# A change to a kernel

A Trainium2 kernel in Tile. Each change is traced through the code before it is run; then its result is given, and at the end why.

## The inputs

From the reference program:

~~~python
D_MODEL = 1024
BATCH = 1
SEQ = 256
DEPTH = 2
SSM_WIDTH = D_MODEL // 4
SSM_GROUP = 16
SSM_GROUPS = SSM_WIDTH // SSM_GROUP
SSM_STATE = 64
HEAD_DIM = 64
DSA_HEADS = (3 * D_MODEL // 8) // HEAD_DIM
DSA_WIDTH = DSA_HEADS * HEAD_DIM
DSA_LATENT = 2 * HEAD_DIM
IDX_HEADS = 4
IDX_DIM = 64
TOPK_MAX = 256
FOX_HEADS = (3 * D_MODEL // 8) // HEAD_DIM
FOX_WIDTH = FOX_HEADS * HEAD_DIM
REL_BUCKETS = 32
REL_MAX_EXACT = 16
REL_MAX_DIST = 128
FFN_HIDDEN = 2816
BLOCK_Q = 128
EPS = 1e-6
NEG = -1e30
IN_SPLITS = (SSM_WIDTH, DSA_WIDTH, DSA_LATENT, IDX_HEADS * IDX_DIM, IDX_DIM, IDX_HEADS,
             FOX_WIDTH, FOX_WIDTH, FOX_WIDTH, FOX_HEADS, D_MODEL, D_MODEL, D_MODEL)
IN_WIDTH = sum(IN_SPLITS)
kernel_name = 'hybrid_s5_dsa_fox_gated_block'
~~~

The reference program's inputs, by name, type and shape:

~~~text
x: float32 [1, 256, 1024]
ffn1_norm: float32 [2, 1024]
ffn1_w_gate: float32 [2, 1024, 2816]
ffn1_w_up: float32 [2, 1024, 2816]
ffn1_w_down: float32 [2, 2816, 1024]
mix_norm: float32 [2, 1024]
w_in: float32 [2, 1024, 5322]
ssm_lambda_re: float32 [2, 16, 64]
ssm_lambda_im: float32 [2, 16, 64]
ssm_log_dt: float32 [2, 16]
ssm_b_re: float32 [2, 16, 64, 16]
ssm_b_im: float32 [2, 16, 64, 16]
ssm_c_re: float32 [2, 16, 16, 64]
ssm_c_im: float32 [2, 16, 16, 64]
ssm_d: float32 [2, 256]
ssm_w_glu: float32 [2, 256, 512]
dsa_kv_norm: float32 [2, 128]
dsa_w_uk: float32 [2, 128, 64]
dsa_w_uv: float32 [2, 128, 64]
rel_bias: float32 [32, 6]
fox_b_f: float32 [2, 6]
w_branch_ssm: float32 [2, 256, 1024]
w_branch_dsa: float32 [2, 384, 1024]
w_branch_fox: float32 [2, 384, 1024]
w_out: float32 [2, 1024, 1024]
ffn2_norm: float32 [2, 1024]
ffn2_w_gate: float32 [2, 1024, 2816]
ffn2_w_up: float32 [2, 1024, 2816]
ffn2_w_down: float32 [2, 2816, 1024]
final_norm: float32 [1024]
~~~

## The kernel

This version passes the check below. Parts that the changes do not touch are left out, as marked.

~~~python
import math
from contextlib import ExitStack
import numpy as np
import concourse.bass as bass
import concourse.tile as tile
from concourse import mybir
F32 = mybir.dt.float32
F32R = mybir.dt.float32r
I32 = mybir.dt.int32
AF = mybir.ActivationFunctionType
OP = mybir.AluOpType
AX = mybir.AxisListType
PSUM = bass.MemoryType.PSUM
DRAM = bass.MemoryType.DRAM
P = 128
T = 256
D = 1024
KT = D // P
F = 2816
FK = F // P
L = 2
H = 6
HD = 64
TOPK = 64
NEG = -1e30
EPS = 1e-6
MAGIC = 12582912.0
U0, QB0, X0, QC0, V0, G0 = 0, 256, 640, 1092, 1860, 2250
CKV, QI, KI, WI, XW = 0, 128, 384, 448, 452
FC, VW = 384, 390
C_FFN1, C_MIX, C_FFN2, C_KV, C_D, C_LRE, C_LIM, C_DT, C_N = 0, 16, 32, 48, 50, 66, 82, 98, 114
SB, CH, NB = 4, 32, T // 4
ORDER = [("gate", "dsa", 0), ("gate", "dsa", 1), ("gate", "fox", 0), ("gate", "fox", 1), ("gate", "ssm", 0),
         ("branch", "dsa", 0), ("branch", "fox", 0), ("gate", "ssm", 1),
         ("glu", "ssm", 0), ("branch", "dsa", 1), ("branch", "ssm", 0), ("branch", "fox", 1), ("branch", "ssm", 1)]
GATE = {"ssm": 0, "dsa": 1, "fox": 2}
BRANCH_K = {"ssm": 2, "dsa": 3, "fox": 3}
WARM = 9
RAW_BUFS = 4
HI_AHEAD, LO_AHEAD = 4, 3
HI_FORCE, LO_FORCE = 2, 1
LATENCY, SAME = 0.2, 0.13
TICK, BACKLOG, PREP, EAGER = 1.5, 1.25, 0.0, -0.5
FEED, PACE = 0.3, 25.0
LAST = 8
T_BANKS = 4
def f_chunks():
    return [(c, min(512, F - c)) for c in range(0, F, 512)]
def plan(a):
    units = []
    def add(w, k0, nk, c0, n):
        k = k0
        while k < k0 + nk:
            m = min(2 if len(units) > 1 else 1, k0 + nk - k)
            units.append((w[k * P:(k + m) * P, c0:c0 + n].rearrange("(k p) c -> p k c", p=P), m, n))
            k += m
    def ffn(l, which):
        wg, wu, wd = (a[f"{which}_w_{n}"][l] for n in ("gate", "up", "down"))
        for i, (c0, n) in enumerate(f_chunks()):
            order = [(wg, 0), (wu, 0), (wg, 4), (wu, 4)] if i == 0 else [(wg, 0), (wg, 4), (wu, 0), (wu, 4)]
            for w, k0 in order:
                add(w, k0, 4, c0, n)
        for d in range(2):
            for k0 in range(0, FK, 4):
                add(wd, k0, min(4, FK - k0), d * 512, 512)
    def mix(l):
        w = a["w_in"][l]
        for k0 in (0, 4):
            add(w, k0, 4, X0, XW)
            add(w, k0, 4, U0, 256)
        for c0, n in ((V0, VW), (QC0, 512), (QC0 + 512, 256), (QB0, 384)):
            for k0 in (0, 4):
                add(w, k0, 4, c0, n)
        for kind, name, d in ORDER:
            if kind == "gate":
                for k0 in (0, 4):
                    add(w, k0, 4, G0 + GATE[name] * D + d * 512, 512)
            elif kind == "glu":
                add(a["ssm_w_glu"][l], 0, 2, 0, 512)
            else:
                add(a[f"w_branch_{name}"][l], 0, BRANCH_K[name], d * 512, 512)
        for k0 in (0, 4):
            for d in range(2):
                add(a["w_out"][l], k0, 4, d * 512, 512)
    for l in range(L):
        ffn(l, "ffn1")
        mix(l)
        ffn(l, "ffn2")
    return units
class Clock:
    def __init__(self):
        self.t = dict.fromkeys(("pe", "dve", "act", "pool", "dma"), 0.0)
        self.done = {}
        self.held = {"dve": [], "pool": []}
    def ready(self, ap, eng=None):
        t, by = self.done.get(ap.tensor.name, (0.0, eng))
        return t + (SAME if by == eng else LATENCY)
    def put(self, eng, cost, outs, ins, shared=False):
        start = max([self.t[eng]] + [self.ready(x, eng) for x in ins])
        if shared:
            for a, b in self.held["pool" if eng == "dve" else "dve"]:
                if a <= start < b:
                    start = b
            self.held[eng] = self.held[eng][-8:] + [(start, start + cost)]
        self.t[eng] = start + cost
        for x in outs:
            done = start + cost + (1.8 if eng == "dma" else 0)
            self.done[x.tensor.name] = max(self.done.get(x.tensor.name, (0.0, eng)), (done, eng))
    def after(self, eng, t):
        self.t[eng] = max(self.t[eng], t)
    def late(self, eng, cost, out, src):
        self.t[eng] += 1.0
        self.done[out.tensor.name] = max(self.t[eng], self.ready(src)) + cost + 3.0, "dma"
    @staticmethod
    def cost(eng, op, out, aps, kw):
        n = 1
        for d in out.shape[1:]:
            n *= d
        if eng == "pe":
            if op == "transpose":
                return 0.107
            if aps[1].dtype == F32:
                return (1 if aps[1].shape[0] > HD else 0.5) * (0.01 + max(n, out.shape[0]) / 600)
            return 0.0135 + max(n / 2400, out.shape[0] / 1200)
        scalars = sum(x.shape[1:] == (1,) or list(x.shape[1:]) == [1] for x in aps[2:])
        if eng == "act":
            return 0.2 + n / 1205 + 0.03 * scalars
        if eng == "pool":
            return 0.16 + n * (2.2e-3 if op == "tensor_tensor" else 3.4e-3 if scalars else 0.8e-3 if op == "memset" else 2e-3)
        if op == "tensor_tensor_reduce":
            scalars = 0
        if op in ("max", "match_replace"):
            n = max(x.shape[-1] for x in aps)
        if op == "tensor_tensor_scan":
            return 0.155 + n * 2e-3
        fast = op in ("tensor_scalar", "tensor_copy", "memset") and not any("ps_" in x.tensor.name for x in aps) and n > 128
        return 0.155 + n * (0.52e-3 if fast else 1.04e-3) + (0.06 * scalars if n > 16 else 0)
    @staticmethod
    def shared(eng, op, aps):
        if eng == "pool":
            return op != "memset"
        ins = [x for x in aps[1:] if "ps_" not in x.tensor.name and x.shape[1:] != (1,) and list(x.shape[1:]) != [1]]
        fast = op in ("tensor_scalar", "tensor_copy") and len(ins) == len(aps) - 1 and "ps_" not in aps[0].tensor.name
        return eng == "dve" and (fast or len(ins) > 1)
class Engine:
    def __init__(self, eng, name, clock):
        self.eng, self.name, self.clock = eng, name, clock
    def __getattr__(self, op):
        f = getattr(self.eng, op)
        def call(*args, **kw):
            aps = [x for x in list(args) + list(kw.values()) if isinstance(x, bass.AP)]
            if op == "dma_start":
# ... lines 153 to 155 left out
                if self.name == "sp":
                    self.clock.put("dma", n / 360e3, aps[:1], aps[1:])
                else:
                    self.clock.late(self.name, n / 360e3, aps[0], aps[1])
            elif aps:
                outs = aps[:1] + [x for k, x in kw.items() if k == "accum_out"]
                if op == "tensor_tensor_reduce":
                    outs.append(aps[-1])
                self.clock.put(self.name, Clock.cost(self.name, op, aps[0], aps, kw), outs, aps[1:],
                               Clock.shared(self.name, op, aps))
            return f(*args, **kw)
        return call
class Engines:
    def __init__(self, nc, clock):
        self.tensor = Engine(nc.tensor, "pe", clock)
        self.vector = Engine(nc.vector, "dve", clock)
        self.scalar = Engine(nc.scalar, "act", clock)
        self.gpsimd = Engine(nc.gpsimd, "pool", clock)
        self.sync = Engine(nc.sync, "sp", clock)
BANK = "bank"
class Trunk:
    def __init__(self, ctx, tc, a, out):
        self.clock = Clock()
        self.tc, self.nc, self.a, self.out = tc, Engines(tc.nc, self.clock), a, out
        self.ctx = ctx
        nc = self.nc
        pool = lambda **kw: ctx.enter_context(tc.tile_pool(**kw))
        self.const = pool(name="const", bufs=1, side="right")
        self.rawp = pool(name="raw", bufs=RAW_BUFS, side="right")
        self.small = pool(name="small", bufs=2, side="right")
        self.hpool = pool(name="h", bufs=1, side="left")
        self.piecep = pool(name="piece", bufs=1, side="left")
        self.accp = pool(name="acc", bufs=4, space=PSUM)
        self.tp = pool(name="tps", bufs=T_BANKS, space=PSUM)
        self.dram = pool(name="scratch", bufs=2, space=DRAM)
        self.tlive, self.tcount = {}, 0
        self.bg, self.wait, self.rank, self.due, self.backlog = [], {}, {}, {}, {}
        self.units = plan(a)
        self.raw, self.split_tiles, self.freed = {}, {}, {}
        self.n_dma = self.n_hi = self.n_lo = self.n_used = 0
    def bank_free(self, n=1):
        return all(self.tcount - T_BANKS + k not in self.tlive for k in range(n))
    def talloc(self):
        i = self.tcount
        assert self.bank_free(), "a scratch bank is still held"
        self.tcount += 1
        t = self.tp.tile([P, 512], F32, tag="t", name="ps_t")
        self.tlive[i] = t
        return i, t
    def bank(self):
        yield BANK
        return self.talloc()
    def banks(self):
        yield lambda: self.bank_free(2)
        return self.talloc(), self.talloc()
    def tfree(self, i):
        del self.tlive[i]
    def spawn(self, gen, rank=0, backlog=BACKLOG):
        self.rank[gen] = rank
        self.wait[gen] = None
        self.due[gen], self.backlog[gen] = math.inf, backlog
        self.bg.append(gen)
        return gen
    def urgency(self, g):
        return self.rank[g] if self.clock.t["pe"] < self.due[g] else 0
    def step(self, g):
        self.now = g
        try:
            self.wait[g] = next(g)
        except StopIteration:
            self.bg.remove(g)
    def blocked(self, g):
        w = self.wait[g]
        if w is BANK:
            return not self.bank_free()
        return not w() if callable(w) else w in self.bg
    def when(self, g):
        w = self.wait[g]
        return self.clock.ready(w) if isinstance(w, bass.AP) else 0.0
    def feed(self):
        now, ready = self.clock.t["pe"] + FEED, self.clock.ready
        while self.n_hi < min(self.n_used + HI_AHEAD, self.n_dma) and ready(self.raw[self.n_hi]) <= now:
            self.feed_hi(self.n_hi + 1)
        while self.n_lo < min(self.n_used + LO_AHEAD, self.n_hi) and ready(self.split_tiles[self.n_lo]) <= now:
            self.feed_lo(self.n_lo + 1)
    def tick(self):
        t = self.clock.t
        now = t["pe"]
        while t["pe"] < now + TICK:
            self.feed()
            for g in sorted(self.bg, key=self.urgency):
                if not self.blocked(g) and self.when(g) <= t["pe"] + EAGER and max(t["dve"], t["act"]) <= now + self.backlog[g]:
                    self.step(g)
                    break
            else:
                return
    def finish(self, *gens):
        while any(g in self.bg for g in gens):
            left = [g for g in gens if g in self.bg and not self.blocked(g)]
            left += [g for g in self.bg if g not in gens and not self.blocked(g)]
            assert left, "no generator can go on"
            self.step(min(left, key=lambda g: (g not in gens, self.when(g))))
    def feed_dma(self, upto):
        while self.n_dma < min(upto, len(self.units)):
            ap, nk, n = self.units[self.n_dma]
            t = self.rawp.tile([P, 2, 512], F32, tag="raw", name="raw")
            self.clock.after("dma", self.freed.get(self.n_dma - RAW_BUFS, 0.0))
            self.nc.sync.dma_start(t[:, :nk, :n], ap)
            self.raw[self.n_dma] = t
            self.n_dma += 1
    def feed_hi(self, upto):
        while self.n_hi < min(upto, len(self.units)):
            i = self.n_hi
            _, nk, n = self.units[i]
            self.feed_dma(i + 1)
            hi = self.piecep.tile([P, 2, 512], F32R, tag="hi", name="hi", bufs=HI_AHEAD + 1)
            self.nc.scalar.activation(hi[:, :nk, :n], self.raw[i][:, :nk, :n], AF.Copy)
            self.split_tiles[i] = hi
            self.n_hi += 1
    def feed_lo(self, upto):
        nc = self.nc
        while self.n_lo < min(upto, len(self.units)):
            i = self.n_lo
            _, nk, n = self.units[i]
            self.feed_hi(i + 1)
            src, hi = self.raw.pop(i)[:, :nk, :n], self.split_tiles[i]
            lo = self.piecep.tile([P, 2, 512], F32R, tag="lo", name="lo", bufs=LO_AHEAD + 1)
            nc.vector.tensor_tensor(lo[:, :nk, :n], src, hi[:, :nk, :n].bitcast(F32), op=OP.subtract)
            self.split_tiles[i] = (hi, lo)
            self.freed[i] = self.clock.ready(lo)
            self.n_lo += 1
            self.feed_dma(i + 1 + RAW_BUFS)
    def weights(self, nk, n):
        done = 0
        while done < nk:
            i = self.n_used
            _, m, w = self.units[i]
            assert w == n and done + m <= nk
            self.n_used += 1
            self.feed_lo(i + 1 + LO_FORCE)
            self.feed_hi(i + 1 + HI_FORCE)
            hi, lo = self.split_tiles.pop(i)
            for j in range(m):
                yield done + j, hi[:, j, :n], lo[:, j, :n]
                self.tick()
            done += m
    def acc(self, n=2):
        return [self.accp.tile([P, 512], F32, tag="acc", name="ps_acc") for _ in range(n)]
    def mm_tok(self, ps, xs, k0, nk, n, first, last):
        mm = self.nc.tensor.matmul
        for k, hi, lo in self.weights(nk, n):
            k += k0
            xh, xl = xs(k)
            for t in range(2):
                c = slice(t * P, t * P + P)
                mm(ps[t][:, :n], xh[:, c], hi, start=k == first, stop=False)
                mm(ps[t][:, :n], xh[:, c], lo, start=False, stop=False)
                mm(ps[t][:, :n], xl[:, c], hi, start=False, stop=k == last)
                if t == 0:
                    self.tick()
    def mm_col(self, ps, xs, k0, nk, n, first, last):
        mm = self.nc.tensor.matmul
        for k, hi, lo in self.weights(nk, n):
            k += k0
            xh, xl = xs(k)
            for i in range(n // P):
                c = slice(i * P, i * P + P)
                o = ps[i // 2][:, (i % 2) * T:(i % 2) * T + T]
                mm(o, hi[:, c], xh, start=k == first and i % 2 == 0, stop=False, skip_group_check=True)
                mm(o, hi[:, c], xl, start=False, stop=False, skip_group_check=True)
                mm(o, lo[:, c], xh, start=False, stop=k == last, skip_group_check=True)
                if i == 1:
                    self.tick()
    def hx(self, k):
        hi, lo = self.hT[k // 4]
        return hi[:, k % 4], lo[:, k % 4]
    def ts(self, o, i, s1, s2=None, op0=OP.mult, op1=None, eng=None):
        eng = eng or self.nc.vector
        if op1 is None:
            eng.tensor_scalar(o, i, s1, None, op0=op0)
        else:
            eng.tensor_scalar(o, i, s1, s2, op0=op0, op1=op1)
    def scale_rows(self, o, i, s):
        if self.clock.t["act"] < self.clock.t["dve"]:
            self.nc.scalar.activation(o, i, AF.Copy, scale=s)
        else:
            self.ts(o, i, s)
    def copy(self, o, i):
        if self.clock.t["act"] < self.clock.t["dve"]:
            self.nc.scalar.activation(o, i, AF.Copy)
        else:
            self.nc.vector.tensor_copy(o, i)
    def rsqrt(self, y, v):
        w = v.shape[1]
        m = self.small.tile([P, 2], F32, tag="rsqm", name="rsqm")[:, :w]
        t = self.small.tile([P, 2], F32, tag="rsqt", name="rsqt")[:, :w]
        self.ts(y.bitcast(I32), v.bitcast(I32), -0.5, 1597463007.0, OP.mult, OP.add)
        self.ts(m, v, -0.5)
        c = [slice(i, i + 1) for i in range(w)]
        for n in range(3):
            for i in c:
                self.ts(t[:, i], y[:, i], y[:, i], m[:, i], OP.mult, OP.mult)
            for i in c:
                self.ts(y[:, i], t[:, i], 1.5, y[:, i], OP.add, OP.mult)
    def poly(self, q, z, coefs, slow=False):
        self.ts(q, z, coefs[0])
        for i, c in enumerate(coefs[1:]):
            if slow or i % 3 == 2:
                yield q if slow else None
            self.nc.vector.scalar_tensor_tensor(q, q, float(c), z, op0=OP.add, op1=OP.mult)
# ... lines 366 to 404 left out
    def squares(self, src, ch, ss, ts=(0, 1)):
        for t in ts:
            j = self.small.tile([P, 512], F32, tag="junk", name="junk", bufs=1)
            self.nc.scalar.activation(j, src[:, t, ch * 512:ch * 512 + 512], AF.Square, accum_out=ss[:, t, ch:ch + 1])
        if ch == 0:
            self.ts(ss[:, :, 0], ss[:, :, 0], 1.0 / D, EPS, OP.mult, OP.add)
    def rstd_of(self, ss):
        v = self.small.tile([P, 2], F32, tag="var", name="var")
        r = self.small.tile([P, 2], F32, tag="rstd", name="rstd")
        self.nc.vector.scalar_tensor_tensor(v, ss[:, :, 1], 1.0 / D, ss[:, :, 0], op0=OP.mult, op1=OP.add)
        self.rsqrt(r, v)
        return r
    def norm_T(self, src, gcol, hT):
        nc = self.nc
        hi, lo = hT
# ... lines 420 to 441 left out
    def new_hT(self, ch):
        return tuple(self.hpool.tile([P, 4, T], F32R, tag=f"h{ch}{n}", name=f"h{ch}{n}") for n in "hl")
# ... lines 444 to 459 left out
    def last_chunk(self, ps, xs):
        nc, x, y = self.nc, self.x, self.y
        mm = nc.tensor.matmul
        tiles = list(self.weights(LAST, 512))
# ... lines 464 to 473 left out
        for t in range(2):
# ... lines 475 to 477 left out
            v = self.small.tile([P, 2], F32, tag="var", name="var")[:, :1]
            r = self.small.tile([P, 2], F32, tag="rstd", name="rstd")[:, :1]
# ... lines 480 to 485 left out
    def new_ss(self):
        self.ss = self.small.tile([P, 2, 2], F32, tag="ss", name="ss")
        self.nexthT = [None, None]
    def ffn(self, nxt):
# ... lines 490 to 493 left out
        with tc.tile_pool(name="ffn", bufs=1, side="left") as pool:
            ath = pool.tile([P, FK, T], F32R, name="ath")
            atl = pool.tile([P, FK, T], F32R, name="atl")
            rstd = None
            pend = None
            def up_T(act, k0, nk):
                yield act
                for b in range(0, nk, 2):
# ... lines 502 to 512 left out
            for ci, (c0, n) in enumerate(f_chunks()):
# ... lines 514 to 529 left out
                s = pool.tile([P, 2, 512], F32, tag="s", name="s")
                act = pool.tile([P, 2, 512], F32, tag="act", name="act", bufs=2)
# ... lines 532 to 539 left out
                for t in range(2):
                    nc.vector.scalar_tensor_tensor(act[:, t, :n], pu[t][:, :n], rstd[:, t:t + 1], s[:, t, :n],
                                                   op0=OP.mult, op1=OP.mult)
                if pend:
                    self.finish(pend)
                pend = self.spawn(up_T(act, c0 // P, n // P), -1)
            ax = lambda k: (ath[:, k], atl[:, k])
            gens = []
            for d in range(2):
                ps = self.acc()
                last = nxt is None and d == 1
                for k0 in range(0, FK - LAST if last else FK, 2):
                    if d == 0 and k0 + 2 > FK - 2:
                        self.finish(pend)
                    self.mm_tok(ps, ax, k0, 2, 512, 0, FK - 1)
# ... lines 555 to 559 left out
    def mix(self, l, nxt):
# ... lines 561 to 565 left out
        with tc.tile_pool(name="mix", bufs=1, side="left") as pool:
            self.mp = pool
            self.wuk = pool.tile([P, P], F32, name="wuk")
            self.wuv = pool.tile([P, HD], F32, name="wuv")
            self.bf = pool.tile([P, H], F32, name="bf")
# ... lines 571 to 581 left out
            rhalf = pool.tile([P, 2], F32, name="rhalf")
            self.ts(rhalf, rstd, 0.5)
            diag = pool.tile([P, 2, P], F32, tag="kd", name="diag")
# ... lines 585 to 589 left out
            rb = pool.tile([P, 2, 384], F32, tag="bm", name="rb")
            rb, rb8 = rb[:, 0, :T], rb[:, 1, :T]
            nc.vector.tensor_copy(rb, ps[:, :T])
            self.ts(rb8, rb, 0.125)
            self.tfree(i)
            xs = pool.tile([P, 2, XW], F32, tag="bl1", name="xs")
            for t in range(2):
                nc.scalar.activation(xs[:, t], px[t][:, :XW], AF.Copy, scale=rstd[:, t:t + 1])
            self.mm_col(pu, self.hx, 4, 4, 256, 0, 7)
            uT = pool.tile([P, 2, T], F32, tag="t1", name="uT")
            self.scaled(uT, [pu[0]], rb, 2)
            self.rows_read = self.qk_read = False
            gen_x = self.spawn(self.indexer(l, xs), 2)
            gen_s = self.spawn(self.ssm(l, uT), 4)
            vs = pool.tile([P, 2, VW], F32, name="vs")
            pv = self.acc()
            for k0 in (0, 4):
                self.mm_tok(pv, self.hx, k0, 4, VW, 0, 7)
            for t in range(2):
                nc.scalar.activation(vs[:, t], pv[t][:, :VW], AF.Copy, scale=rstd[:, t:t + 1])
            gen_g = self.spawn(self.forget(l, vs), 1)
            qcT = pool.tile([P, 3, T], F32, name="qcT")
            kcT = pool.tile([P, 3, T], F32, name="kcT")
            pq = self.acc()
            for k0 in (0, 4):
                self.mm_col(pq, self.hx, k0, 4, 512, 0, 7)
            pk = self.acc(1)
            self.scaled(qcT[:, 0:2], pq[:1], rb8, 2)
            nc.vector.tensor_tensor(qcT[:, 2], pq[1][:, :T], rb8, op=OP.mult)
            nc.vector.tensor_tensor(kcT[:, 0], pq[1][:, T:], rb, op=OP.mult)
            for k0 in (0, 4):
                self.mm_col(pk, self.hx, k0, 4, 256, 0, 7)
            self.scaled(kcT[:, 1:3], pk, rb, 2)
            gen_f = self.spawn(self.fox(gen_g, qcT, kcT, vs), 3)
            qbT = pool.tile([P, 3, T], F32, name="qbT")
            pq = self.acc()
            for k0 in (0, 4):
                self.mm_col(pq, self.hx, k0, 4, 384, 0, 7)
            self.scaled(qbT, pq, rb8, 3)
            self.qbT = qbT
            self.rows_read = True
            gate, merged, left = {}, [None, None], [3, 3]
            mgens = []
            self.new = [None, None]
            for kind, name, d in ORDER:
                if kind == "gate":
                    g = gate[name, d] = pool.tile([P, 2, 512], F32, tag="gate", name="gate", bufs=5)
                    pg = self.acc()
                    for k0 in (0, 4):
                        self.mm_tok(pg, self.hx, k0, 4, 512, 0, 7)
                    for t in range(2):
                        nc.scalar.activation(g[:, t], pg[t], AF.Tanh, scale=rhalf[:, t:t + 1])
                    continue
                if kind == "glu":
                    self.finish(gen_s)
                    self.ssm_T = self.glu()
                    continue
                if name != "ssm":
                    self.finish(*((gen_x,) if name == "dsa" else (gen_g, gen_f)))
                hi, lo = getattr(self, f"{name}_T")
                nk = BRANCH_K[name]
                pb = self.acc()
                self.mm_tok(pb, lambda k: (hi[:, k], lo[:, k]), 0, nk, 512, 0, nk - 1)
                g = gate[name, d]
                left[d] -= 1
                for t in range(2):
                    nc.vector.scalar_tensor_tensor(g[:, t], g[:, t], 1.0, pb[t], op0=OP.add, op1=OP.mult)
                    if merged[d] is not None:
                        m = merged[d][:, t]
                        nc.vector.tensor_tensor(m, m, g[:, t], op=OP.add)
                if merged[d] is None:
                    merged[d] = g
                if not left[d]:
                    self.new[d] = self.new_hT(d)
                    mgens.append(self.spawn(self.norm_T(merged[d], None, self.new[d]), -1))
            self.hT = self.new
            po = [self.acc(), self.acc()]
# ... lines 667 to 674 left out
    def scaled(self, o, ps, r, n):
        for i in range(0, n, 2):
            m = min(2, n - i)
            self.nc.vector.tensor_tensor(o[:, i:i + m], ps[i // 2][:, :m * T].rearrange("p (k t) -> p k t", t=T),
                                         r.unsqueeze(1).to_broadcast([P, m, T]), op=OP.mult)
    PARTS = ((slice(0, P), 0, P), (slice(P, 384), 1, T))
    def indexer(self, l, xs):
        nc, pool = self.nc, self.mp
        stt = nc.vector.scalar_tensor_tensor
        kd = pool.tile([P, 2, 2, HD], F32, tag="kd", name="kd")
        nc.vector.tensor_copy(kd, xs[:, :, KI:KI + HD].unsqueeze(2).to_broadcast([P, 2, 2, HD]))
        wi = pool.tile([P, 2, 4], F32, name="wi")
        self.ts(wi, xs[:, :, WI:WI + 4], 0.5)
        yield xs
        i, ps = yield from self.bank()
        for h in range(2):
            for t in range(2):
                nc.tensor.transpose(ps[:, h * T + t * P:h * T + t * P + P], xs[:, t, QI + h * P:QI + h * P + P], self.ident)
        yield ps
        qk = pool.tile([P, 3, T], F32, tag="bh2", name="qk")
# ... lines 695 to 705 left out
        score = pool.tile([P, 384], F32, tag="pt1", name="score", bufs=2)
        for p in range(2):
# ... lines 708 to 714 left out
            rel = pool.tile([P, 2, 384], F32, tag="st1", name="rel", bufs=2)
# ... lines 716 to 720 left out
                    b = self.ccm[:, T - n:] if h == 0 else score[:, c]
                    stt(score[:, c], rel[:, e, c], wi[:, t, h:h + 1], b, op0=OP.mult, op1=OP.add)
                if e == 0:
                    yield
        self.qk_read = True
        sc = pool.tile([P, 2], F32, name="sc")
        for t in range(2):
            j = self.small.tile([P, 512], F32, tag="junk", name="junk", bufs=1)
            nc.scalar.activation(j[:, :P], xs[:, t, CKV:CKV + P], AF.Square, accum_out=sc[:, t:t + 1])
        latent = self.spawn(self.latent(l, xs, sc), 1)
        for rd in range(TOPK // 8):
            for c, t, n in self.PARTS:
                m8 = pool.tile([P, 8], F32, tag="m8", name="m8", bufs=2)
                nc.vector.max(m8, score[:, c])
                nc.vector.match_replace(score[:, c], m8, score[:, c], -3e38)
                yield
        madd = pool.tile([P, 384], F32, name="madd")
        self.ts(madd, score, -2e38, NEG, OP.is_gt, OP.mult)
        def bias(p):
            bm = pool.tile([P, 2, 384], F32, tag="bm", name="bm")
            for c, t, n in self.PARTS:
                nc.gpsimd.tensor_tensor(bm[:, :, c], madd[:, c].unsqueeze(1).to_broadcast([P, 2, n]),
                                        self.biasT[:, 2 * p:2 * p + 2, T - n:], op=OP.add)
            return bm
        yield latent
        yield lambda: self.rows_read
        yield from self.attend(self.qbT, lambda p, r: self.kdT[r, :], bias, lambda h, t: self.vd[:, t], "1")
    def latent(self, l, xs, sc):
        nc, pool = self.nc, self.mp
        self.ts(sc, sc, 1.0 / P, EPS, OP.mult, OP.add)
        rc = pool.tile([P, 2], F32, name="rc")
        self.rsqrt(rc, sc)
        yield
        cn = pool.tile([P, 2, P], F32, tag="kd", name="cn")
        for t in range(2):
            self.ts(cn[:, t], xs[:, t, CKV:CKV + P], rc[:, t:t + 1])
        yield cn
        i, ps = yield from self.bank()
        for t in range(2):
            nc.tensor.transpose(ps[:, t * P:t * P + P], cn[:, t], self.ident)
        yield ps
        cT = pool.tile([P, T], F32, tag="kd", name="cT")
        nc.scalar.activation(cT, ps[:, :T], AF.Copy, scale=self.cols[:, C_KV + l:C_KV + l + 1])
        self.tfree(i)
        yield cT
        i, ps = yield from self.bank()
        nc.tensor.matmul(ps[:, :T], self.wuk, cT, start=True, stop=True)
        for t in range(2):
            nc.tensor.matmul(ps[:, T + t * HD:T + t * HD + HD], cT[:, t * P:t * P + P], self.wuv, start=True, stop=True)
        yield ps
        self.kdT = pool.tile([P, T], F32, name="kdT")
        nc.scalar.activation(self.kdT, ps[:, :T], AF.Copy)
        self.vd = pool.tile([P, 2, HD], F32, name="vd")
        nc.scalar.activation(self.vd, ps[:, T:T + P].rearrange("p (t d) -> p t d", t=2), AF.Copy)
        self.tfree(i)
    def attend(self, qT, keys, bias, vals, s):
        nc, pool = self.nc, self.mp
        hi = pool.tile([P, 3, T], F32R, tag=f"bh{s}", name="bh")
        lo = pool.tile([P, 3, T], F32R, tag=f"bl{s}", name="bl")
        setattr(self, "dsa_T" if s == "1" else "fox_T", (hi, lo))
        scored, used = [], [0]
        def scores():
            bm = bias(0)
            for p in range(H // 2):
                yield lambda: p < used[0] + 2
                got = yield from self.banks()
                for q, k in ((slice(P, T), slice(0, T)), (slice(0, P), slice(0, P))):
# ... lines 788 to 792 left out
                x = pool.tile([P, 2, 384], F32, tag=f"st{s}", name="st", bufs=2)
                mn, rs = (pool.tile([P, 2, 2], F32, tag=f"{n}{s}", name=n, bufs=2) for n in ("mn", "rs"))
                for e, (i, ps) in enumerate(got):
                    for c, t, n in self.PARTS:
                        nc.vector.tensor_tensor_reduce(x[:, e, c], ps[:, c], bm[:, e, c], -1.0, 3e38, OP.add, OP.min, mn[:, e, t:t + 1])
                    self.tfree(i)
                    for c, t, n in self.PARTS:
# ... lines 800 to 804 left out
                scored.append((x, rs))
        self.spawn(scores(), self.rank[self.now])
        for p in range(H // 2):
            yield lambda: len(scored) > p
            st, rs = scored[p]
            yield st
            ri = pool.tile([P, 2, 2], F32, tag=f"ri{s}", name="ri", bufs=2)
            nc.vector.reciprocal(ri, rs)
            pt = []
            for e in range(2):
# ... lines 815 to 822 left out
                x = pool.tile([P, 384], F32, tag=f"pt{s}", name="pt", bufs=2)
# ... lines 824 to 833 left out
            nc.scalar.activation(hi[:, p], ps[:, :T], AF.Copy)
            nc.vector.tensor_tensor(lo[:, p], ps[:, :T], hi[:, p].bitcast(F32), op=OP.subtract)
            self.tfree(i)
    def forget(self, l, vs):
        nc, pool = self.nc, self.mp
        tt, stt = nc.vector.tensor_tensor, nc.vector.scalar_tensor_tensor
        f, e, z, z2, q = (pool.tile([P, 2, H], F32, name=f"ft{i}") for i in range(5))
        yield vs
        tt(f, vs[:, :, FC:FC + H], self.bf.unsqueeze(1).to_broadcast([P, 2, H]), op=OP.add)
        yield f
        stt(z, f, -1.0, f, op0=OP.mult, op1=OP.min)
        yield z
        nc.scalar.activation(e, z, AF.Exp)
        yield e
        self.ts(z, e, 2.0, None, OP.add)
        yield z
        nc.vector.reciprocal(z, z)
        yield z
        tt(z, z, e, op=OP.mult)
        self.ts(f, f, 0.0, None, OP.min)
        yield z
        tt(z2, z, z, op=OP.mult)
        yield z2
        yield from self.poly(q, z2, [1 / 15, 1 / 13, 1 / 11, 1 / 9, 1 / 7, 1 / 5, 1 / 3], True)
        yield q
        stt(z, q, 1.0, z, op0=OP.add, op1=OP.mult)
        yield z
        stt(f, z, -2.0, f, op0=OP.mult, op1=OP.add)
        yield f
        i, ps = yield from self.bank()
        for t in range(2):
            nc.tensor.transpose(ps[:H, t * P:t * P + P], f[:, t], self.ident)
        yield ps
        cum = pool.tile([H, T], F32, name="cum")
        self.ts(cum, ps[:H, :T], -1.0)
        self.tfree(i)
        nc.vector.tensor_tensor_scan(cum, self.ones[:H, 0:1].to_broadcast([H, T]), cum, 0.0, op0=OP.mult, op1=OP.add)
        scr = self.dram.tile([H, T], F32, name="cumd")
        nc.gpsimd.dma_start(scr, cum)
        self.sums = self.spread(scr, 0)
        self.cumd = scr
        yield self.sums
    def spread(self, scr, p):
        n = self.mp.tile([P, 2, 384], F32, tag="fm", name="fm", bufs=2)
        self.nc.gpsimd.dma_start(n[:, :, P:], bass.AP(tensor=scr.tensor, offset=scr.offset + 2 * p * T, ap=[[0, P], [T, 2], [1, T]]))
        return n
    def fox(self, before, qcT, kcT, vs):
        nc, pool = self.nc, self.mp
        yield before
        yield lambda: self.qk_read
        yield kcT
        def bias(p):
            fm = self.sums
            if p + 1 < H // 2:
                self.sums = self.spread(self.cumd, p + 1)
            for o, i, n in ((slice(0, P), slice(P, 2 * P), P), (slice(P, 384), slice(P, 384), T)):
                nc.gpsimd.tensor_tensor(fm[:, :, o], fm[:, :, i], self.ccm[:, T - n:].unsqueeze(1).to_broadcast([P, 2, n]), op=OP.add)
            return fm
        yield from self.attend(qcT, lambda p, r: kcT[r, p, :], bias, lambda h, t: vs[:, t, h * HD:h * HD + HD], "2")
    def ssm(self, l, uT):
        nc, pool = self.nc, self.mp
        tt = nc.vector.tensor_tensor
        gen, begin = self.now, self.clock.t["pe"]
        quads = [(slice(m * CH, m * CH + CH), slice(i * CH, i * CH + CH), m, i) for m in range(4) for i in range(SB)]
        late = lambda n: self.due.__setitem__(gen, begin + n * PACE)
        late(0)
        yield uT
        u4 = pool.tile([P, 8, NB], F32, tag="u4", name="u4")
        for r, o, m, i in quads:
            self.copy(u4[o, m::4], uT[r].rearrange("p k (j i) -> p k i j", i=SB)[:, :, i])
            if i == SB - 1:
                yield
        late(1)
        w = pool.tile([P, 2, 8, NB], F32, tag="w", name="w")
        st = pool.tile([P, 2, 8, NB], F32, tag="st", name="state")
        half = [P, 2, 4, NB]
        yield u4
        for h in (0, 4):
            hs = slice(h, h + 4)
            cc = self.cs[:, hs].unsqueeze(1).to_broadcast(half)
            ss = self.sn[:, hs].unsqueeze(1).to_broadcast(half)
            i, ps = yield from self.bank()
# ... lines 916 to 922 left out
            t1 = pool.tile(half, F32, tag="t1", name="t1")
            t2 = pool.tile(half, F32, tag="t2", name="t2")
# ... lines 925 to 936 left out
            g1 = pool.tile(half, F32, tag="t1", name="g1")
            g2 = pool.tile(half, F32, tag="t2", name="g2")
            tt(g1, w[:, :, hs], cc, op=OP.mult)
            yield
            tt(g2, w[:, :, hs], ss, op=OP.mult)
            yield
            tt(st[:, 0, hs], g1[:, 0], g2[:, 1], op=OP.subtract)
            tt(st[:, 1, hs], g1[:, 1], g2[:, 0], op=OP.add)
            yield
            late(2)
        late(3)
        yield st
        i, y = yield from self.bank()
        y = y.rearrange("p (c t) -> p c t", c=8)
        for c in range(8):
            nc.tensor.matmul(y[:, c], self.kt[:, c], u4[:, c], start=c == 0, stop=False, skip_group_check=True)
            for j in range(2):
                nc.tensor.matmul(y[:, c, 1:], self.cx[:, j, c].rearrange("p k m -> p (k m)"), st[:, j, c, :NB - 1],
                                 start=False, stop=j == 1, skip_group_check=True)
            yield
        yield y
        q = pool.tile([P, 8, NB], F32, tag="t1", name="q")
        v = pool.tile([P, 8, NB], F32, tag="t2", name="v")
# ... lines 960 to 962 left out
        tt(q, q, y, op=OP.mult)
        nc.scalar.activation(q, q, AF.Tanh, scale=math.sqrt(2 / math.pi))
        yield q
        nc.vector.scalar_tensor_tensor(v, q, 1.0, y, op0=OP.add, op1=OP.mult)
        self.tfree(i)
        yield v
        vT = pool.tile([P, 2, T], F32, tag="u4", name="vT")
# ... lines 970 to 975 left out
    def halves(self, v, tag):
        both = self.mp.tile([P, 2, 2, T], F32R, tag=tag, name="ahl")
        hi, lo = both[:, 0], both[:, 1]
        self.nc.scalar.activation(hi, v, AF.Copy, scale=0.5)
        self.nc.vector.scalar_tensor_tensor(lo, v, 0.5, hi.bitcast(F32), op0=OP.mult, op1=OP.subtract)
        return hi, lo
    def glu(self):
        nc, pool = self.nc, self.mp
        pz = self.acc()
        self.mm_col(pz, lambda k: (self.geT[0][:, k], self.geT[1][:, k]), 0, 2, 512, 0, 1)
        th = pool.tile([P, 2, T], F32, tag="t2", name="th")
        v = pool.tile([P, 2, T], F32, tag="t1", name="av")
        nc.scalar.activation(th, pz[1].rearrange("p (k t) -> p k t", k=2), AF.Tanh, scale=0.5)
        nc.vector.scalar_tensor_tensor(v, th, 1.0, pz[0].rearrange("p (k t) -> p k t", k=2), op0=OP.add, op1=OP.mult)
        return self.halves(v, "st")
    def prep_once(self, pool, begun):
# ... lines 992 to 994 left out
        W = 16
        t3 = [pool.tile([P, W], F32, name=f"e{i}") for i in range(3)]
        dt = pool.tile([P, W], F32, name="dt")
        lr, li = self.cols[:, C_LRE:C_LRE + W], self.cols[:, C_LIM:C_LIM + W]
        yield from self.exp(dt, self.cols[:, C_DT:C_DT + W], t3)
        x = pool.tile([P, W], F32, name="lrdt")
        tt(x, lr, dt, op=OP.mult)
        self.mag = self.const.tile([P, W], F32, name="mag")
        yield from self.exp(self.mag, x, t3)
        ang = pool.tile([P, 8, W], F32, name="ang")
# ... lines 1005 to 1009 left out
        self.er = self.const.tile([P, 8, W], F32, name="er")
        self.ei = self.const.tile([P, 8, W], F32, name="ei")
        t4 = [pool.tile([P, 8, W], F32, name=f"sc{i}") for i in range(4)]
        yield from self.sincos(self.ei, self.er, ang, t4)
        m2 = pool.tile([P, W], F32, name="m2")
        self.mag4 = self.const.tile([P, W], F32, name="mag4")
        self.pw = self.const.tile([P, 2, 4, W], F32, name="pw")
        self.pwr = self.const.tile([P, 2, 4, W], F32, name="pwr")
# ... lines 1018 to 1023 left out
        nr, den, t = (pool.tile([P, W], F32, name=n) for n in ("nr", "den", "t16"))
# ... lines 1025 to 1039 left out
        self.sr = self.const.tile([P, W], F32, name="sr")
        self.si = self.const.tile([P, W], F32, name="si")
# ... lines 1042 to 1047 left out
    def loads(self, ss, early, begun):
        yield early
        for t in range(2):
            self.nc.sync.dma_start(self.x[:, t], self.a["x"][0, t * P:t * P + P])
        for ch in range(2):
            yield self.x
            self.squares(self.x, ch, ss)
        self.summed = True
        self.nc.sync.dma_start(self.ident, self.a["c_ident"])
        yield begun
        self.nc.sync.dma_start(self.ccm, self.a["c_causal"])
    def units_on(self, n):
        u = self.n_used + n
        yield lambda: self.n_used >= u
    def prep_bias(self, pool, begun):
        nc = self.nc
        yield begun
        oh = pool.tile([32, 384], F32, name="oh")
        rel = pool.tile([32, H], F32, name="relb")
        anti = pool.tile([P, P], F32, name="anti")
# ... lines 1068 to 1074 left out
        r = pool.tile([H, 384], F32, name="relrow")
        nc.vector.tensor_copy(r, ps[:H, :384])
        self.tfree(i)
        scr = self.dram.tile([H, 384], F32, name="reld")
        nc.gpsimd.dma_start(scr, r)
        toe = pool.tile([P, KT, T], F32, tag="xT", name="toe")[:, :H]
# ... lines 1081 to 1089 left out
    def prep_layer(self, l, pool, first=None):
# ... lines 1091 to 1094 left out
        b = pool.tile([P, 2, 8, 16], F32, name="bT")
        nc.sync.dma_start(b, a["l_b"][l])
        c = pool.tile([P, 2, 8, 16], F32, name="cT")
        nc.sync.dma_start(c, a["l_c"][l])
        cx = self.cx = self.const.tile([P, 2, 8, SB, CH], F32, tag="cx", name="cx")
        bp = pool.tile([P, KT, T], F32, tag="sq", name="bp").rearrange("p k t -> p (k t)")
        bp = bp.rearrange("p (j c k m) -> p j c k m", j=2, c=8, k=SB)
        m1, m2 = (pool.tile([P, SB, 8, 16], F32, name=f"pm{j}") for j in range(2))
        b0 = pool.tile([P, 2, 8, CH], F32, name="b0")
        kt = self.kt = self.const.tile([P, 8, P], F32, tag="kt", name="kt")
# ... lines 1105 to 1109 left out
        cc = pool.tile([P, 2, 8, 16], F32, name="cs_")
# ... lines 1111 to 1138 left out
        xt = self.xt = self.const.tile([P, 2, 8, P], F32, tag="xt", name="xt")
# ... lines 1140 to 1165 left out
        self.mg = self.const.tile([P, 8, NB], F32, tag="mg", name="mg")
        nc.gpsimd.tensor_copy(self.mg, self.mag4[:, ls].unsqueeze(2).to_broadcast([P, 8, NB]))
        nc.gpsimd.memset(self.mg[:, :, 0:1], 0.0)
        self.cs = self.const.tile([P, 8, NB], F32, tag="cs", name="cs")
        self.sn = self.const.tile([P, 8, NB], F32, tag="sn", name="sn")
        nc.gpsimd.memset(self.cs[:, :, 0:1], 1.0)
        nc.gpsimd.memset(self.sn[:, :, 0:1], 0.0)
        tmp = pool.tile([P, 8, NB // 2], F32, name="dbl")
# ... lines 1174 to 1186 left out
    def first_T(self, xT, k):
        hi, lo = (n[:, k % 4] for n in self.nexthT[k // 4])
        g = self.cols[:, C_FFN1 + k:C_FFN1 + k + 1]
        self.nc.scalar.activation(hi, xT[:, k], AF.Copy, scale=g)
        self.nc.vector.scalar_tensor_tensor(lo, xT[:, k], g, hi.bitcast(F32), op0=OP.mult, op1=OP.subtract)
    def warm_up(self):
        i, ps = self.talloc()
        for _ in range(WARM):
            self.nc.tensor.matmul(ps[:, :P], self.ones, self.ones, start=True, stop=True)
        self.tfree(i)
    def run(self):
        nc, tc, a = self.nc, self.tc, self.a
        cst = self.const
        self.cols = cst.tile([P, C_N], F32, name="cols")
        nc.sync.dma_start(self.cols, a["l_cols"])
        self.x = cst.tile([P, 2, D], F32, name="x")
        self.ident = cst.tile([P, P], F32, name="ident")
        self.ones = cst.tile([P, P], F32, name="ones")
        nc.vector.memset(self.ones, 1.0)
        warm = cst.tile([P, 1], F32, name="warm")
        nc.scalar.activation(warm, self.ones[:, 0:1], AF.Silu)
        self.ccm = cst.tile([P, T], F32, name="ccm")
        self.biasT = cst.tile([P, H, T], F32, name="biasT")
# ... lines 1210 to 1212 left out
        for l in range(L):
            with tc.tile_pool(name="prep", bufs=1, side="right") as pp:
                gens = []
                if l == 0:
                    xT = pp.tile([P, KT, T], F32, tag="xT", name="xT")
# ... lines 1218 to 1237 left out
    def late(self, name, shape):
        return self.ctx.enter_context(self.tc.tile_pool(name=name, bufs=1)).tile(shape, F32, name=name + "_t")
def trunk(tc, out, **a):
    with ExitStack() as ctx:
        t = Trunk(ctx, tc, a, out)
        ctx.enter_context(tc.manual_schedule())
        t.run()
def constants():
    p = np.arange(P)
    k = np.arange(T)
    d = np.maximum(255 - np.arange(384), 0)
    big = 16 + (np.log(np.maximum(d, 1).astype(np.float32) / np.float32(16)) / np.float32(math.log(8)) * np.float32(16)).astype(np.int32)
    bucket = np.where(d < 16, d, np.minimum(big, 31))
    return {
        "c_ident": np.eye(P, dtype=np.float32),
        "c_anti": np.ascontiguousarray(np.eye(P, dtype=np.float32)[::-1]),
        "c_causal": np.where(k[None, :] - P > p[:, None], np.float32(NEG), np.float32(0)),
        "c_buckets": (bucket[None, :] == np.arange(32)[:, None]).astype(np.float32),
    }
def layouts(inputs):
    g = {n: np.asarray(v) for n, v in inputs.items()}
    rows = [g[n].reshape(-1, P) for n in ("ffn1_norm", "mix_norm", "ffn2_norm", "dsa_kv_norm")]
    rows.append(np.tile(g["ssm_d"].reshape(-1, CH), (1, SB)))
# ... lines 1261 to 1272 left out
LAID_OUT = ("ffn1_norm", "mix_norm", "ffn2_norm", "dsa_kv_norm", "ssm_d", "ssm_lambda_re", "ssm_lambda_im", "ssm_log_dt",
            "ssm_b_re", "ssm_b_im", "ssm_c_re", "ssm_c_im")
def arguments(inputs):
    return {**{n: v for n, v in inputs.items() if n not in LAID_OUT}, **constants(), **layouts(inputs)}
def kernel(**inputs):
# ... lines 1278 to 1282 left out
    for name, v in arguments(inputs).items():
        v = np.ascontiguousarray(v)
        arrays[f"in_{name}_dram"] = v
        args[name] = nc.dram_tensor(f"in_{name}_dram", v.shape, mybir.dt.from_np(v.dtype), kind="ExternalInput").ap()
    out = nc.dram_tensor("out_0_dram", (1, T, D), F32, kind="ExternalOutput").ap()
# ... lines 1288 to 1292 left out
~~~

## The check

Each version is built for the chip and then run in the instruction-level simulator with its race detector on. The run must end, and the outputs must be finite and agree with the reference within bounds. A version can fail by a data race, a semaphore race, a deadlock, NaN or inf, wrong values, a read of memory that it has not written, or a refusal by the build. The simulator fills memory that was never written with NaN and refuses most reads of bytes that still belong to an earlier tile. Tile gives a tile its slot at its first write; tiles of one tag take their slots in the order in which the code first writes them, while other ready work may be reordered; a deadlock over slots is found when the kernel is built.

## Change 1, to the kernel above

~~~diff
--- before.py
+++ after.py
@@ -30,9 +30,8 @@
 FC, VW = 384, 390
 C_FFN1, C_MIX, C_FFN2, C_KV, C_D, C_LRE, C_LIM, C_DT, C_N = 0, 16, 32, 48, 50, 66, 82, 98, 114
 SB, CH, NB = 4, 32, T // 4
-ORDER = [("gate", "dsa", 0), ("gate", "dsa", 1), ("gate", "fox", 0), ("gate", "fox", 1), ("gate", "ssm", 0),
-         ("branch", "dsa", 0), ("branch", "fox", 0), ("gate", "ssm", 1),
-         ("glu", "ssm", 0), ("branch", "dsa", 1), ("branch", "ssm", 0), ("branch", "fox", 1), ("branch", "ssm", 1)]
+ORD = "gate.dsa.0 gate.dsa.1 gate.fox.0 gate.fox.1 gate.ssm.0 glu.ssm.0 branch.ssm.0 gate.ssm.1 branch.dsa.0 branch.fox.0 branch.ssm.1 branch.dsa.1 branch.fox.1"
+ORDER = [(k, n, int(d)) for k, n, d in (x.split(".") for x in ORD.split())]
 GATE = {"ssm": 0, "dsa": 1, "fox": 2}
 BRANCH_K = {"ssm": 2, "dsa": 3, "fox": 3}
 WARM = 9
@@ -43,6 +42,14 @@
 TICK, BACKLOG, PREP, EAGER = 1.5, 1.25, 0.0, -0.5
 FEED, PACE = 0.3, 25.0
 LAST = 8
+RX, RS, RG, RF = 2, 4, 1, 3
+BACKLOG = 4.0
+EAGER = -0.2
+RX = -0.5
+RG = -0.4
+RF = -0.3
+PACE = 40.0
+GB = 5
 T_BANKS = 4
 def f_chunks():
     return [(c, min(512, F - c)) for c in range(0, F, 512)]
@@ -232,22 +239,23 @@
     def when(self, g):
         w = self.wait[g]
         return self.clock.ready(w) if isinstance(w, bass.AP) else 0.0
-    def feed(self):
+    def feed(self, hi=HI_AHEAD, lo=LO_AHEAD):
         now, ready = self.clock.t["pe"] + FEED, self.clock.ready
-        while self.n_hi < min(self.n_used + HI_AHEAD, self.n_dma) and ready(self.raw[self.n_hi]) <= now:
+        while self.n_hi < min(self.n_used + hi, self.n_dma) and ready(self.raw[self.n_hi]) <= now:
             self.feed_hi(self.n_hi + 1)
-        while self.n_lo < min(self.n_used + LO_AHEAD, self.n_hi) and ready(self.split_tiles[self.n_lo]) <= now:
+        while self.n_lo < min(self.n_used + lo, self.n_hi) and ready(self.split_tiles[self.n_lo]) <= now:
             self.feed_lo(self.n_lo + 1)
     def tick(self):
         t = self.clock.t
         now = t["pe"]
         while t["pe"] < now + TICK:
-            self.feed()
+            self.feed(3, 2)
             for g in sorted(self.bg, key=self.urgency):
                 if not self.blocked(g) and self.when(g) <= t["pe"] + EAGER and max(t["dve"], t["act"]) <= now + self.backlog[g]:
                     self.step(g)
                     break
             else:
+                self.feed()
                 return
     def finish(self, *gens):
         while any(g in self.bg for g in gens):
@@ -599,15 +607,15 @@
             uT = pool.tile([P, 2, T], F32, tag="t1", name="uT")
             self.scaled(uT, [pu[0]], rb, 2)
             self.rows_read = self.qk_read = False
-            gen_x = self.spawn(self.indexer(l, xs), 2)
-            gen_s = self.spawn(self.ssm(l, uT), 4)
+            gen_x = self.spawn(self.indexer(l, xs), RX)
+            gen_s = self.spawn(self.ssm(l, uT), RS)
             vs = pool.tile([P, 2, VW], F32, name="vs")
             pv = self.acc()
             for k0 in (0, 4):
                 self.mm_tok(pv, self.hx, k0, 4, VW, 0, 7)
             for t in range(2):
                 nc.scalar.activation(vs[:, t], pv[t][:, :VW], AF.Copy, scale=rstd[:, t:t + 1])
-            gen_g = self.spawn(self.forget(l, vs), 1)
+            gen_g = self.spawn(self.forget(l, vs), RG)
             qcT = pool.tile([P, 3, T], F32, name="qcT")
             kcT = pool.tile([P, 3, T], F32, name="kcT")
             pq = self.acc()
@@ -620,7 +628,7 @@
             for k0 in (0, 4):
                 self.mm_col(pk, self.hx, k0, 4, 256, 0, 7)
             self.scaled(kcT[:, 1:3], pk, rb, 2)
-            gen_f = self.spawn(self.fox(gen_g, qcT, kcT, vs), 3)
+            gen_f = self.spawn(self.fox(gen_g, qcT, kcT, vs), RF)
             qbT = pool.tile([P, 3, T], F32, name="qbT")
             pq = self.acc()
             for k0 in (0, 4):
@@ -633,7 +641,7 @@
             self.new = [None, None]
             for kind, name, d in ORDER:
                 if kind == "gate":
-                    g = gate[name, d] = pool.tile([P, 2, 512], F32, tag="gate", name="gate", bufs=5)
+                    g = gate[name, d] = pool.tile([P, 2, 512], F32, tag="gate", name="gate", bufs=GB)
                     pg = self.acc()
                     for k0 in (0, 4):
                         self.mm_tok(pg, self.hx, k0, 4, 512, 0, 7)
@@ -727,7 +735,7 @@
         for t in range(2):
             j = self.small.tile([P, 512], F32, tag="junk", name="junk", bufs=1)
             nc.scalar.activation(j[:, :P], xs[:, t, CKV:CKV + P], AF.Square, accum_out=sc[:, t:t + 1])
-        latent = self.spawn(self.latent(l, xs, sc), 1)
+        latent = self.spawn(self.latent(l, xs, sc), RX)
         for rd in range(TOPK // 8):
             for c, t, n in self.PARTS:
                 m8 = pool.tile([P, 8], F32, tag="m8", name="m8", bufs=2)
~~~

### Trace

1. Hunks in diff order.
 - `ORDER` is rebuilt from the string `ORD`. It drives the "gate" tag, the `acc` PSUM tiles, the weight units in `plan` and the loop in `mix`.
 - New constants: `RX, RS, RG, RF`, finally -0.5, 4, -0.4, -0.3. `BACKLOG` is 4.0, `EAGER` -0.2, `PACE` 40, `GB` 5.
 - `feed(hi, lo)` takes limits. `tick` calls `feed(3, 2)` inside the loop and `feed()` when no generator can go on. This touches tags "hi", "lo" and "raw".
 - `indexer`, `forget`, `fox` and `latent` are spawned with the new ranks (`ssm` keeps 4), which affects when their tiles and scratch banks are emitted.
 - The gate tile takes `bufs=GB`, the same 5 as before.

2. Parsing. `"gate.dsa.0".split(".")` gives three strings, and `int(d)` yields 0 or 1. The list has 13 entries: six gates, one glu, six branches. Each (name, d) gate precedes its branch: ssm 0 is gate five and its branch comes seventh; ssm 1 is gated eighth and used eleventh. `glu` comes sixth, before `branch.ssm.0`, so `ssm_T` exists. Names and dictionary keys close.

3. Weight stream. Do `plan` and `mix` still agree? Both iterate over the same `ORDER`: gate gives 4+4 rows, glu 2, branch `BRANCH_K[name]`. `assert w == n and done + m <= nk` holds, since each `add` starts its own split. This closes.

4. Feed limits. "hi" has 5 slots and "lo" 4. With `hi=3, lo=2` the loop looks ahead less than before; `feed()` restores 4 and 3. `weights` still forces `feed_lo(i + 2)` and `feed_hi(i + 3)` before popping `split_tiles[i]`. The last unit is bounded by `len(self.units)`. No piece is used before it is split, and lookahead stays under the slot counts.

5. Ranks. `sorted(self.bg, key=self.urgency)` accepts floats. `norm_T` at -1 still leads. Could `indexer` at -0.5 run too early? Its `attend` is gated by `yield latent` and `yield lambda: self.rows_read`; the "bm" tile is not rewritten until `scaled(qbT...)` has been emitted, because `rows_read` is set afterwards. `fox` waits for `qk_read`, so "bh2" (held by `qk`) is not overwritten first. `EAGER` and `BACKLOG` only change when a generator is stepped. The inner part of `attend` is left out, so its bank order is not traced further; the printed waits are unchanged.

6. Glu moved up. `self.finish(gen_s)` runs all of `ssm` before `glu` writes "t2", "t1" and then "st". "st" last held the scan state, which is read by the `y` matmuls inside `ssm`, and these are emitted already. The slots "t1" and "t2" held `q` and `v`, also read within `ssm`. Closed, apart from the tail of `ssm`, which is left out.

7. The gate tag, counted by hand with 5 slots. First the old order:
 - five gates fill 5 slots: dsa0, dsa1, fox0, fox1, ssm0.
 - `branch dsa 0` sets `merged[0]` = dsa0, which stays held.
 - `branch fox 0` adds fox0 into dsa0 by `tensor_tensor(m, m, g[:, t], op=OP.add)`, the last read of fox0, so one slot is released.
 - `gate ssm 1` is the sixth tile and takes that slot. Five suffices.

8. The new order, same count:
 - trips 1 to 5 write dsa0, dsa1, fox0, fox1, ssm0: 5 live, 0 free.
 - trip 6, `glu`, touches no gate tile.
 - trip 7, `branch.ssm.0`: `merged[0]` is None, so the add is skipped and `merged[0] = g` keeps ssm0 live. `left[0]` goes 3 to 2. Released: none.
 - trip 8, `gate.ssm.1`: `pool.tile(... tag="gate", bufs=GB)` is a sixth tile, first written by `nc.scalar.activation(g[:, t], pg[t], AF.Tanh, ...)`. It needs a slot.
 Is any of the five dead by then? dsa0 is read at trip 9, fox0 at trip 10, dsa1 at trip 12, fox1 at trip 13, and ssm0 is `merged[0]`, added into at trips 9 and 10 and then read by `norm_T`. All five have readers later in the code.

9. Could later work release dsa0 without the blocked write? Its last use is the DVE add of trip 9, written after the Tanh. The trunk enters `tc.manual_schedule()`, so the printed order is the issue order on each engine, and everything written after the Tanh on ScalarE waits until the Tanh is given a slot. ScalarE is also a strict FIFO queue per the Trainium skill's TensorE page: the hi splits (`nc.scalar.activation(hi[...], ..., AF.Copy)`) and any ACT work of the remaining `attend` called from `self.finish(gen_x)` stand behind that Tanh. Any later piece that trip 9's chain needs closes the cycle on the engine itself: Tanh waits for the DVE read of dsa0, that waits for `pb`, and `pb` for splits behind Tanh. Some pieces may be split ahead (up to 4 units), so the engine cycle is likely but not certain.

10. Other slots on that path. `acc` has 4 banks: trip 7 takes 2 and trip 8 takes 2, then trip 9 takes the two of trip 7, freed by its DVE reads. That is not the obstacle. For the second half: merged[0] completes at trip 10, and trips 11 to 13 use ssm1, dsa1, fox1. No further gate is allocated. The peak is six tiles, once, against `GB = 5`. The situation is the same in both layers, so layer 0 meets it first.

11. Weighing. Weights order, split lookahead, ranks and the early glu close on printed lines. The gate tag does not: a sixth first write with all five slots awaiting readers placed after it in a manually ordered program. The forecast is a slot deadlock, found when the kernel is built. The remaining doubt is whether the scheduler can pull trip 9 past the Tanh.

Verdict before the run: it deadlocks (chance of passing: 5 in 100).

### Result

The version deadlocked.

~~~text
DeadlockException: Deadlock detected!
Tile raw_3581 (needed by I-3582, InstDMACopy from kernel.py::173) is waiting for a slot of tag 'raw' (without tag= or offset=, a tile's tag is its name) of pool 'raw' (bufs=4); all of that tag's slots are held by raw_3458, raw_3498, raw_3519, raw_3542.
Tile gate_3436 (needed by I-3564, InstActivation from kernel.py::173) is waiting for a slot of tag 'gate' (without tag= or offset=, a tile's tag is its name) of pool 'mix' (bufs=5); all of that tag's slots are held by gate_2650, gate_2759, gate_2911, gate_3069, gate_3219.
If the tiles on a line above must be live at the same time, raise bufs= for their tag or give some of them another tag.
  line 1296, in kernel: with _tile.TileContext(nc) as tc:
~~~

## Trying a fix

Step 8 found it: gate_3436, needed by I-3564, is `gate.ssm.1`; gate_2650 to gate_3219 fill `bufs=5`. The raw_3581 line likely follows from it. Allocating `gate.ssm.1` after `branch.dsa.0` releases dsa0's slot first, without a sixth 4 KiB tile.

~~~diff
--- before.py
+++ after.py
@@ -31,5 +31,5 @@
 C_FFN1, C_MIX, C_FFN2, C_KV, C_D, C_LRE, C_LIM, C_DT, C_N = 0, 16, 32, 48, 50, 66, 82, 98, 114
 SB, CH, NB = 4, 32, T // 4
-ORD = "gate.dsa.0 gate.dsa.1 gate.fox.0 gate.fox.1 gate.ssm.0 glu.ssm.0 branch.ssm.0 gate.ssm.1 branch.dsa.0 branch.fox.0 branch.ssm.1 branch.dsa.1 branch.fox.1"
+ORD = "gate.dsa.0 gate.dsa.1 gate.fox.0 gate.fox.1 gate.ssm.0 glu.ssm.0 branch.ssm.0 branch.dsa.0 gate.ssm.1 branch.fox.0 branch.ssm.1 branch.dsa.1 branch.fox.1"
 ORDER = [(k, n, int(d)) for k, n, d in (x.split(".") for x in ORD.split())]
 GATE = {"ssm": 0, "dsa": 1, "fox": 2}
~~~

After `branch.dsa.0`, dsa1, fox0, fox1 and the merged ssm0 are live, so `gate.ssm.1` makes five. Later trips allocate no gate. `plan` follows the same `ORDER`, and ssm 1 is still gated before its branch. Space is unchanged. The risk is a second slot cycle: `finish(gen_x)` now comes one gate earlier, and the new ranks emit `attend`, partly left out, in another order. The printed waits guard the shared tags, so passing is likely. Chance of passing: 83 in 100.

The patched version passed the check.

The pass confirms that five slots suffice once dsa 0 is added into ssm 0 before `gate.ssm.1`; it was not run on a chip. The patch cures the fault for the check and keeps the early glu, ranks and feed limits. It gives up the place of `gate.ssm.1` ahead of `finish(gen_x)`. Raising `GB` to 6 is untested and would cost 4 KiB per partition.

## Why change 1 failed

The deciding rule is in the check's text: a tile takes its slot at its first write. The Tanh of `gate.ssm.1` is a sixth first write with `bufs=5`, and every slot is released only by code after it; the build, under `tc.manual_schedule()`, brought no such release ahead of it. Before the change, `branch.dsa.0` kept its tile as `merged[0]`, and `branch.fox.0` then added its own tile into it and released a slot before `gate.ssm.1`.

On a chip. The build stops while the instructions are being ordered, so no program exists and nothing reaches a chip.

The trace in hindsight. Step 8 decided it, and steps 7 and 10 hold as well. The failed build settles the doubt left in steps 9 and 11: it did not bring the release ahead of the Tanh. Step 9's account of splits queued behind the Tanh fits the raw line, but the message does not prove it. Steps 5 and 6 left parts of `attend` and the tail of `ssm` open; the pass of the patched version shows no fault there in its order, which differs from the failing one by one swap.

To carry over. When a manually scheduled order of tile-producing and tile-consuming steps is rearranged, count the live tiles of the tag at each new first write against `bufs`. A consumer that keeps its tile as the accumulator, like the first `branch` of each half, releases nothing.
